# A change to a kernel

A Trainium2 kernel in raw Bass. Each change is traced through the code before it is run; then its result is given, and at the end why.

## The inputs

From the reference program:

~~~python
D_MODEL = 1024
BATCH = 1
SEQ = 256
DEPTH = 4
N_MIXERS = 3
N_A = (DEPTH + 2) // 3
N_B = (DEPTH + 1) // 3
N_C = DEPTH // 3
EPS = 1e-6
GM_CHUNK = 128
GM_GROUPS = 8
GM_INNER = 2 * D_MODEL
GM_GROUP_DIM = GM_INNER // GM_GROUPS
MLA_HEADS = 8
MLA_Q_RANK = D_MODEL // 4
MLA_KV_RANK = D_MODEL // 8
MLA_NOPE = 128
MLA_ROPE = 64
MLA_V = 128
ROPE_THETA = 10000.0
ATTN_BLOCK = 128
HG_HEADS = 8
HG_DK = 128
HG_DV = D_MODEL // HG_HEADS
HG_CHUNK = 64
FF_DIM = 2816
CONV_W = 3
DEPTH_2 = 2
D_MIX = D_MODEL
GROUP_DIM = 64
W_A = D_MIX // 4
W_SSD = D_MIX // 2
W_CONF = D_MIX - W_A - W_SSD
A_CONV = 3
SSD_HEAD_DIM = 64
SSD_HEADS = W_SSD // SSD_HEAD_DIM
SSD_GROUPS = 2
SSD_STATE = 128
SSD_CONV = 4
SSD_CHUNK = 128
SSD_XBC = W_SSD + 2 * SSD_GROUPS * SSD_STATE
CONF_KERNEL = 31
IN_COLS = 3 * W_A + W_SSD + SSD_XBC + SSD_HEADS + 2 * W_CONF
D_FF = ((8 * D_MODEL // 3 + 127) // 128) * 128
N_EXPERTS = 8
TOP_K = 2
D_FF_EXPERT = 7 * D_MODEL // 2
MOE_BLOCK = 128
EPS_2 = 1e-5
def setup_inputs(seed=0):
    out = dict(first_inputs(seed))
    for name, value in second_inputs(seed + 1).items():
        if name != "x":
            out[name + "_2"] = value
    return out
def setup_inputs(seed=0):
    import zlib
    import numpy as np
    out = dict(_drawn_inputs(seed))
    spreads = {}
    factors = {'conf_ln_g_2': 3.507,
     'conf_ln_b_2': 4.223,
     'norm_final_2': 8.125,
     'mla_q_norm_g': 3.006,
     'ssd_norm_w_2': 3.172,
     'norm_ffn_2': 2.934}
    for name, (base, spread) in spreads.items():
        noise = np.random.default_rng([zlib.crc32(name.encode()), seed]).standard_normal(out[name].shape)
        drawn = base * np.exp(spread * noise) if base else spread * noise
        out[name] = __import__('jax').numpy.asarray(drawn.astype(out[name].dtype))
    for name, factor in factors.items():
        out[name] = (out[name] * factor).astype(out[name].dtype)
    return out
~~~

## The kernel

This version passes the check below. Parts that the changes do not touch are left out, as marked.

~~~python
from contextlib import ExitStack
import concourse.bass as bass
from concourse import mybir
import numpy as np
F32 = mybir.dt.float32
I32 = mybir.dt.int32
ALU = mybir.AluOpType
ACT = mybir.ActivationFunctionType
AX_X = mybir.AxisListType.X
P = 128
TOK = 256
D = 1024
KD = D // P
# ... lines 14 to 19 left out
HEADS = 8
Q_RANK, KV_RANK, NOPE, ROPE = 256, 128, 128, 64
ATT_SCALE = float((NOPE + ROPE) ** -0.5)
ROPE_THETA = 10000.0
W_A, W_SSD, W_CONF = 256, 512, 256
SSD_HEADS, SSD_GROUPS = 8, 2
# ... lines 26 to 31 stand in the diff
SLAB_TILES = 16
ADA_SLABS = DEPTH * 6 * D // 256
ADA_ACT = 6
SLABS = {
    "ada": (6 * D // 256, 16), "gm_in": (2 * GM_INNER // 256, 16), "gm_out": (8, 16),
    "mla_a": (3, 16), "mla_qb": (3, 16), "mla_kvb": (1, 16), "mla_o": (4, 16),
# ... lines 38 to 65 left out
def column_layout():
    at, n = {}, 0
    for name, cols in [
# ... lines 69 to 72 left out
        ("ssd_norm", 2 * 4), ("conf_conv", 2 * 2 * 32), ("conf_ln_g", 2 * 2), ("conf_ln_b", 2 * 2),
        ("norm_ffn_2", 2 * KD), ("norm_final_2", KD), ("inv_freq", 1), ("rope_sign", 1),
        ("router", KD * EXPERTS),
    ]:
        at[name] = n
        n += cols
# ... lines 79 to 86 stand in the diff
        self.seen = {}
        self.made = 0
    def tick(self):
        self.made += 1
        return self.sem
    def own(self, eng):
        eng.wait_ge(self.sem, self.made)
    def wait(self, eng, n=1):
        self.seen[eng] = self.seen.get(eng, 0) + n
        eng.wait_ge(self.sem, self.seen[eng])
    def now(self, eng):
        return self.seen.get(eng, 0)
    def skip(self, eng, n):
        self.seen[eng] = self.seen.get(eng, 0) + n
def build(nc, ins, out, stages=STAGES):
    order = program_order(stages)
    first_slab, n = {}, 0
    for sec in order:
        first_slab[sec] = n
        n += SLABS[sec[0]][0]
    with ExitStack() as ctx:
        def sb(name, shape, dt=F32):
            return ctx.enter_context(nc.sbuf_tensor(name, shape, dt))
        def sem(name):
            return ctx.enter_context(nc.semaphore(name))
        ring = sb("ring", [P, RING, SLAB_TILES * P])
        X = sb("X", [P, KD, TOK])
        H = sb("H", [P, KD, TOK])
        T = sb("T", [P, KD, TOK])
        C = sb("C", [P, 4, 2, TOK])
        A = sb("A", [P, 32, TOK])
        B = sb("B", [P, 64, TOK])
# ... lines 119 to 121 left out
        rt = sb("rt", [P, 6, 2, EXPERTS])
        vec = sb("vec", [P, NCOL])
        con = sb("con", [P, NCONST])
        mod = sb("mod", [P, DEPTH * 48])
        cact = sb("cact", [P, KD])
        acol = sb("acol", [P, KD])
        gcol = sb("gcol", [P, KD])
        eps = sb("eps", [P, 2])
# ... lines 130 to 136 stand in the diff
        negm = con[:, CONST["neg"]:CONST["neg"] + P]
        ones = con[:, CONST["ones"]:CONST["ones"] + P]
        ones_wide = con[:, CONST["ones"]:CONST["ones"] + TOK]
        def V(name, i=0, n=1):
            return vec[:, COL[name] + i:COL[name] + i + n]
        def sel(h):
            return con[:, CONST["sel"] + h * P:CONST["sel"] + (h + 1) * P]
        w_ready = [sem(f"w_ready{b}") for b in range(RING)]
        in_ready = Count(sem("in_ready"))
        out_done = sem("out_done")
        slab_done = sem("slab_done")
        pe_done = Count(sem("pe_done"))
        free_act = sem("free_act")
        free_dve = sem("free_dve")
        act_step = Count(sem("act_step"))
        dve_step = Count(sem("dve_step"))
        act_done = Count(sem("act_done"))
        act_pe = Count(sem("act_pe"))
        dve_act = Count(sem("dve_act"))
        dve_pe = Count(sem("dve_pe"))
        h_ready = Count(sem("h_ready"))
        silu_done = Count(sem("silu_done"))
# ... lines 159 to 165 stand in the diff
        ada_sum = sem("ada_sum")
        CREDIT = 4
        freed = {"act": CREDIT, "dve": CREDIT}
        def norm_of(kind, i):
            if kind == "final_1":
                return 0, None, X, COL["final_g"], None, None
            if kind == "final_2":
                return 1, None, H, COL["norm_final_2"], None, None
            if kind in ("hybrid", "swiglu", "moe"):
                return 1, None, H, COL["norm_mix_2" if kind == "hybrid" else "norm_ffn_2"] + i * KD, None, None
            m = i * 48 + (24 if kind == "ffn" else 0)
            return 0, m, H, COL["ffn_g" if kind == "ffn" else "mix_g"] + i * KD, m + KD, m + 2 * KD
        def run(do):
            for kind, i in stages:
                if kind != "ada":
# ... lines 181 to 186 stand in the diff
            n = SLABS[name][0]
            who = {"gm_in": "act", "mla_a": "act", "mla_qb": "act", "mla_kvb": "act", "hg_in": "act",
                   "hy_in": "act"}.get(name, "dve")
            banks = {"ada": 0, "gm_out": 4, "ff_down": 4, "sw_down": 4, "moe_down": 4, "mla_qb": 12,
                     "mla_kvb": 8}.get(name, n)
            return banks, who
        before, total = {}, dict(freed)
# ... lines 194 to 200 left out
        def _(sp):
            sp.dma_start(vec[:, :], ins["vectors"]).then_inc(in_ready.sem, 16)
            sp.dma_start(con[:, :], ins["constants"]).then_inc(in_ready.sem, 16)
            for name, use in order:
                if name.startswith("moe") and use > 0:
                    continue
                n, tiles = SLABS[name]
                g0 = first_slab[(name, use)]
                src = ins["w_" + name]
# ... lines 210 to 229 stand in the diff
                    for b in range(RING):
                        sp.dma_start(ring[:, b, 0:tiles * P], src[use * n + b]).then_inc(w_ready[b], 16)
                    sp.dma_start(X[:, :, :], ins["x"]).then_inc(in_ready.sem, 16)
                    sp.dma_start(wsbs[:, :, :], ins["spatial"]).then_inc(in_ready.sem, 16)
                    sp.dma_start(posi[:, :], ins["positions"]).then_inc(in_ready.sem, 16)
                    s = RING
                rounds = (n - s) // RING
                if rounds > 1:
                    with sp.Fori(0, rounds) as i:
                        for b in range(RING):
                            g = g0 + s + b
                            sp.wait_ge(slab_done, i * RING + (g - RING + 1))
                            sp.dma_start(ring[:, g % RING, 0:tiles * P],
                                         src[i * RING + (use * n + s + b)]).then_inc(w_ready[g % RING], 16)
                    s += rounds * RING
                for t in range(s, n):
                    g = g0 + t
                    sp.wait_ge(slab_done, g - RING + 1)
                    sp.dma_start(ring[:, g % RING, 0:tiles * P], src[use * n + t])\
                      .then_inc(w_ready[g % RING], 16)
            h_ready.wait(sp, h_total)
            sp.dma_start(out, H[:, :, :]).then_inc(out_done, 16)
            sp.wait_ge(out_done, 16)
        @block.tensor
        def _(pe):
            mm = nc.tensor.matmul
            def slab_wait(g, r=0):
                pe.wait_ge(w_ready[g % RING], r * 16 + 16 * (g // RING + 1))
            def banks_back(sec):
                pe.wait_ge(free_act, before[sec]["act"])
                pe.wait_ge(free_dve, before[sec]["dve"])
            def bank_wait(sec, m, r=0):
                _, who = bank_uses(sec[0])
                pe.wait_ge({"act": free_act, "dve": free_dve}[who], r + (before[sec][who] + m - 3))
            def pair(bank, slot, src, n=TOK):
                for j in range(2):
                    for k in range(KD):
                        last = mm(bank[:, j * n:(j + 1) * n], ring[:, slot, k * 256 + j * P:k * 256 + j * P + P],
                                  src[:, k, :], start=(k == 0), stop=(k == KD - 1))
                return last
            def gemm(sec, src, n=TOK, slabs=None):
                g0 = first_slab[sec]
                count = slabs or SLABS[sec[0]][0]
# ... lines 273 to 275 left out
                if rounds > 1:
                    with pe.Fori(0, rounds) as i:
                        for b in range(4):
                            slab_wait(g0 + b, i)
                            bank_wait(sec, b, i * 4)
                            pair(ps[b], (g0 + b) % RING, src, n).then_inc(slab_done, 1)
                    s = rounds * 4
                for t in range(s, count):
                    slab_wait(g0 + t)
                    bank_wait(sec, t)
                    pair(ps[t % 4], (g0 + t) % RING, src, n).then_inc(slab_done, 1)
            def deep_body(sec, src, i, kt, per_tile, r0):
                g0 = first_slab[sec]
                per_slab = kt // per_tile
                s = 0
                for m in range(2):
                    pe.wait_ge(free_dve, i * 2 + r0[0] + (before[sec]["dve"] + m - 1))
                    for j in range(2):
                        for part in range(per_tile):
                            g = g0 + s
                            pe.wait_ge(w_ready[g % RING], i * (16 * per_tile) + r0[1] + 16 * (g // RING + 1))
                            for k in range(per_slab):
                                kk = part * per_slab + k
                                last = mm(ps[m][:, j * TOK:(j + 1) * TOK],
                                          ring[:, g % RING, k * P:(k + 1) * P], src[:, kk, :],
                                          start=(kk == 0), stop=(kk == kt - 1))
                            last.then_inc(slab_done, 1)
                            s += 1
# ... lines 304 to 311 left out
            def norm(_):
                dve_pe.wait(pe)
                stat(ps[4][:, 0:TOK], [T[:, k, :] for k in range(KD)]).then_inc(pe_done.sem, 1)
            def ada(_):
                with pe.Fori(0, ADA_SLABS // 4) as i:
                    for b in range(4):
# ... lines 318 to 321 left out
                        last.then_inc(slab_done, 1)
            def gmlp(i):
# ... lines 324 to 326 left out
                pe.wait_ge(free_act, before[("gm_out", j)]["act"])
# ... lines 328 to 330 left out
                for q in range(KG // 2):
                    act_pe.wait(pe)
                    if q >= 2:
                        act_pe.wait(pe)
# ... lines 335 to 339 left out
                act_pe.wait(pe, 2)
# ... lines 341 to 361 left out
            def mla(i):
# ... lines 363 to 409 left out
                for h in range(HEADS):
# ... lines 411 to 418 left out
                    act_pe.wait(pe, 2 if h else 1)
# ... lines 420 to 424 left out
                act_pe.wait(pe)
                gemm(("mla_o", 0), B[:, 40:48, :])
            def hgrn(i):
# ... lines 428 to 430 left out
                g0 = first_slab[sec] + 12
                for b in range(4):
                    slab_wait(g0 + b)
# ... lines 434 to 439 left out
                    last.then_inc(slab_done, 1)
# ... lines 441 to 457 left out
                pe.wait_ge(free_act, before[("hg_in", 0)]["act"] + 16)
# ... lines 459 to 474 left out
            def hybrid(i):
# ... lines 476 to 482 left out
                act_pe.wait(pe)
# ... lines 484 to 488 left out
                pe.wait_ge(free_act, before[("hy_out", i)]["act"])
                for g in range(SSD_GROUPS):
                    dst = ps[2 + g]
# ... lines 492 to 494 left out
                def spread(h):
                    mm(ps[h % 2][:, 0:TOK], sel(h), B[:, 21, :], start=True, stop=True).then_inc(pe_done.sem, 1)
# ... lines 497 to 517 left out
                act_pe.wait(pe)
                dve_pe.wait(pe)
                gemm(("hy_out", i), B[:, 56:64, :])
            def moe(_):
                h_ready.wait(pe, KD)
                banks_back(("moe_up", 0))
                for t in range(2):
                    for k in range(KD):
# ... lines 526 to 556 stand in the diff
        @block.scalar
        def _(act):
            af = nc.scalar.activation
            def step(ins):
                ins.then_inc(act_step.tick(), 1)
                act_step.own(act)
            def evac(sec, func, dst, count=None, m0=0):
                g0 = first_slab[sec] + m0
                count = count or SLABS[sec[0]][0]
                rounds = count // 4
                s = 0
                if rounds > 1:
                    with act.Fori(0, rounds) as i:
                        for b in range(4):
                            act.wait_ge(slab_done, i * 4 + (g0 + b + 1))
                            af(dst(i * 4 + b), ps[b][:, :], func).then_inc(free_act, 1)
                    s = rounds * 4
                for t in range(s, count):
                    act.wait_ge(slab_done, g0 + t + 1)
                    af(dst(t), ps[t % 4][:, :], func).then_inc(free_act, 1)
# ... lines 577 to 580 left out
            def norm(arg):
                e, shift = arg[0], arg[1]
                pe_done.wait(act)
                root(R[:, 0, :], ps[4][:, 0:TOK], D, e).then_inc(act_done.tick(), 1)
# ... lines 585 to 589 left out
            def ada(_):
                af(cact[:, :], V("c", 0, KD), ACT.Silu).then_inc(act_done.tick(), 1)
                act_done.own(act)
                with act.Fori(0, ADA_SLABS // 4) as i:
                    for b in range(4):
                        act.wait_ge(w_ready[b], i * 16 + 16)
# ... lines 596 to 599 left out
            def gmlp(i):
# ... lines 601 to 604 left out
                root(R[:, 0, :], ps[4][:, 256:512], GM_INNER).then_inc(act_done.tick(), 1)
                dve_act.wait(act)
                for k in range(KG):
                    ins = af(A[:, KG + k, :], A[:, KG + k, :], ACT.Identity,
                             bias=V("gm_ln_b", j * KG + k), scale=V("gm_ln_g", j * KG + k))
                    if k % 2:
                        ins.then_inc(act_pe.tick(), 1)
# ... lines 612 to 616 left out
            def copy_vt(q):
                pe_done.wait(act)
                af(B[:, 16 + 2 * q:18 + 2 * q, :].rearrange("p a t -> p (a t)"), ps[4 + q % 2][:, :],
                   ACT.Copy).then_inc(act_pe.tick(), 1)
            def ffn(i):
                sec = ("ff_up", i)
                g0 = first_slab[sec]
                f0 = before[sec]["dve"]
                def one(m, b, i4):
                    act.wait_ge(slab_done, i4 + (g0 + b + 1))
                    act.wait_ge(free_dve, i4 + (f0 + b))
# ... lines 628 to 632 left out
                    act.wait_ge(free_dve, i4 + (f0 + b + 1))
                    af(C[:, b % 4, 0, :], C[:, b % 4, 0, :], ACT.Silu).then_inc(silu_done.sem, 1)
# ... lines 635 to 639 left out
            def swiglu(_):
                g0 = first_slab[("sw_up", 0)]
                with act.Fori(0, KF // 4) as i:
                    for b in range(4):
                        act.wait_ge(slab_done, i * 4 + (g0 + b + 1))
                        af(C[:, b, 0, :], ps[b][:, 0:TOK], ACT.Silu).then_inc(silu_done.sem, 1)
                for m in range(KF // 4 * 4, KF):
                    act.wait_ge(slab_done, g0 + m + 1)
                    af(C[:, m % 4, 0, :], ps[m % 4][:, 0:TOK], ACT.Silu).then_inc(silu_done.sem, 1)
            def mla(_):
                dve_act.wait(act)
                af(B[:, 60, :], B[:, 60, :], ACT.Sin)
                af(B[:, 61, :], B[:, 61, :], ACT.Sin).then_inc(act_done.tick(), 1)
# ... lines 653 to 655 left out
                root(R[:, 1, :], ps[4][:, 256:512], KV_RANK).then_inc(act_done.tick(), 1)
                g = first_slab[("mla_qb", 0)]
                for m in range(12):
                    if m % 4 == 3:
                        act.wait_ge(slab_done, g + m // 4 + 1)
# ... lines 661 to 669 left out
                for b in range(4):
                    if b == 3:
                        act.wait_ge(slab_done, g + 1)
# ... lines 673 to 676 left out
                for h in range(HEADS):
# ... lines 678 to 681 left out
                    af(s[:, P:384], s[:, P:384], ACT.Exp, bias=small[:, o + 3:o + 4],
                       accum_out=small[:, o + 5:o + 6]).then_inc(act_done.tick(), 1)
# ... lines 684 to 688 left out
                    af(T[:, 4 + 2 * (h % 2):6 + 2 * (h % 2), :].rearrange("p a t -> p (a t)")[:, 0:384],
                       ps[2 + h % 2][:, 0:384], ACT.Copy).then_inc(act_pe.tick(), 1)
                    pe_done.wait(act)
                    af(B[:, 40 + h, :], ps[4 + h % 2][:, 0:TOK], ACT.Copy).then_inc(act_pe.tick(), 1)
            def hgrn(_):
                dve_act.wait(act)
                af(lbs[:, 0:4, :], lbs[:, 0:4, :], ACT.Exp).then_inc(act_done.tick(), 1)
                evac(("hg_in", 0), ACT.Copy, tiles(A), count=12)
                act.wait_ge(free_act, before[("hg_in", 0)]["act"] + 12)
                af(A[:, 8:16, :], A[:, 8:16, :], ACT.Sigmoid).then_inc(act_done.tick(), 1)
                g0 = first_slab[("hg_in", 0)] + 12
                iv = A[:, 24:32, :].rearrange("p (t a) c -> p t (a c)", t=2)
                for b in range(4):
                    act.wait_ge(slab_done, g0 + b + 1)
# ... lines 703 to 705 left out
                af(B[:, 8:16, :], B[:, 8:16, :], ACT.Ln).then_inc(act_done.tick(), 1)
                for _ in LEVELS:
                    dve_act.wait(act)
                    step(af(B[:, 24:32, :], B[:, 24:32, :], ACT.Abs))
                    af(B[:, 24:32, :], B[:, 24:32, :], ACT.Exp, scale=-1.0).then_inc(act_done.tick(), 1)
# ... lines 711 to 719 left out
                ins.then_inc(act_done.tick(), 1)
            def hybrid(i):
# ... lines 722 to 725 left out
                af(small[:, 0:1], V("a_log", i), ACT.Exp).then_inc(act_done.tick(), 1)
                pe_done.wait(act)
                af(B[:, 22:24, :].rearrange("p a t -> p (a t)"), ps[4][:, :], ACT.Copy).then_inc(act_done.tick(), 1)
                dve_act.wait(act)
                af(B[:, 12:20, :], B[:, 4:12, :], ACT.Silu).then_inc(act_pe.tick(), 1)
                af(B[:, 40:44, :], A[:, 6:10, :], ACT.Silu)
                af(A[:, 20:22, :], A[:, 20:22, :], ACT.Sigmoid).then_inc(act_done.tick(), 1)
                pe_done.skip(act, 2)
                for h in range(SSD_HEADS):
                    dve_act.wait(act)
                    m = T[:, 4 + 2 * (h % 2):6 + 2 * (h % 2), :].rearrange("p a t -> p (a t)")[:, 0:384]
                    af(m, m, ACT.Exp).then_inc(act_done.tick(), 1)
                pe_done.skip(act, SSD_HEADS + SSD_HEADS // 2)
                pe_done.wait(act)
                root(B[:, 52:54, :].rearrange("p a t -> p (a t)"), ps[0][:, :], 256, 1).then_inc(act_done.tick(), 1)
                pe_done.skip(act, 1)
                pe_done.wait(act)
                root(R[:, 0, :], ps[1][:, TOK:512], W_CONF, 1).then_inc(act_done.tick(), 1)
                dve_act.wait(act)
                for k in range(2):
                    ins = af(B[:, 62 + k, :], A[:, 2 + k, :], ACT.Silu, bias=V("conf_ln_b", i * 2 + k),
                             scale=V("conf_ln_g", i * 2 + k))
                ins.then_inc(act_pe.tick(), 1)
            def moe(_):
                pe_done.skip(act, 1)
# ... lines 751 to 768 stand in the diff
                 "hybrid": hybrid, "swiglu": swiglu, "moe": moe})
        @block.vector
        def _(dve):
            tt, ts, stt = nc.vector.tensor_tensor, nc.vector.tensor_scalar, nc.vector.scalar_tensor_tensor
            def step(ins):
                ins.then_inc(dve_step.tick(), 1)
                dve_step.own(dve)
            def wide(ap, n):
                return ap.rearrange("p (o t) -> p o t", o=1).to_broadcast([P, n, TOK])
            def residual(sec, per_bank, gated):
                g0 = first_slab[sec]
                for m in range(4):
                    dve.wait_ge(slab_done, g0 + per_bank * (m + 1))
# ... lines 782 to 787 left out
                    else:
                        xs = X[:, 2 * m:2 * m + 2, :].rearrange("p a t -> p (a t)")
                        ins = tt(xs, xs, ps[b][:, :], ALU.add)
                    ins.then_inc(free_dve, 1)
                dve.wait_ge(free_dve, before[sec]["dve"] + 4)
            def norm(arg):
                _, shift, dst, gain, scale, gate = arg
                pe_done.skip(dve, 1)
                tt(T[:, :, :], X[:, :, :], X[:, :, :], ALU.mult).then_inc(dve_pe.tick(), 1)
# ... lines 797 to 800 left out
                act_done.wait(dve)
# ... lines 802 to 814 left out
            def ada(_):
                act_done.wait(dve)
                cs = cact[:, ADA_ACT:KD].rearrange("p (k o) -> p k o", o=1).to_broadcast([P, KD - ADA_ACT, 256])
                with dve.Fori(0, ADA_SLABS // 4) as i:
                    for b in range(4):
                        dve.wait_ge(w_ready[b], i * 16 + 16)
# ... lines 821 to 826 left out
                dve.wait_ge(slab_done, ADA_SLABS)
                step(tt(mod[:, :], ps[4][:, 0:DEPTH * 48], V("ada_b", 0, DEPTH * 48), ALU.add))
            def gmlp(i):
# ... lines 830 to 838 left out
                act_done.wait(dve)
# ... lines 840 to 851 left out
            def ffn(i):
                sec = ("ff_up", i)
                def one(m, b, i4):
# ... lines 855 to 864 left out
                    ins.then_inc(free_dve, 1)
                    dve.wait_ge(free_dve, i4 + (before[sec]["dve"] + b + 1))
                    dve.wait_ge(silu_done.sem, i4 + (silu_done.now(dve) + b + 1))
# ... lines 868 to 876 left out
            def swiglu(_):
                s0 = silu_done.now(dve)
                with dve.Fori(0, KF // 4) as i:
                    for b in range(4):
                        dve.wait_ge(silu_done.sem, i * 4 + (s0 + b + 1))
                        tt(A[:, bass.ds(i * 4 + b, 1), :].rearrange("p a t -> p (a t)"), C[:, b, 0, :],
                           ps[b][:, TOK:512], ALU.mult).then_inc(free_dve, 1)
                for m in range(KF // 4 * 4, KF):
                    dve.wait_ge(silu_done.sem, s0 + m + 1)
# ... lines 886 to 940 left out
            def hgrn(_):
                lb = lbs[:, 0:4, :]
                src = vec[:, COL["hg_lb"]:COL["hg_lb"] + DEPTH * KD].rearrange("p (d k) -> p d k", d=DEPTH)
# ... lines 944 to 967 left out
                def gather(n):
                    pe_done.wait(dve)
                    if n == 0:
                        for b in range(2):
                            ins = nc.vector.tensor_copy(att[:, 4 * b:4 * b + 4, 1, :],
                                                        ps[4 + b][:, :].rearrange("p (h c) -> p h c", c=P))
                        ins.then_inc(dve_pe.tick(), 1)
                        return
                    m = con[:, CONST["mask"] + (n - 1) * P:CONST["mask"] + n * P]
                    m = m.rearrange("p (o c) -> p o c", o=1).to_broadcast([P, 4, P])
                    for b in range(4):
                        ins = tt(T[:, 2 * b:2 * b + 2, :].rearrange("p a (r c) -> p (a r) c", c=P),
                                 ps[4 + b][:, :].rearrange("p (r c) -> p r c", c=P), m, ALU.mult)
                    ins.then_inc(dve_pe.tick(), 1)
                    dve_pe.own(dve)
                    t4 = T[:, :, :].rearrange("p h (r c) -> p h r c", c=P)
                    if n == 1:
                        step(nc.vector.tensor_copy(att[:, :, 0:3:2, :], t4))
                    else:
                        ins = tt(att[:, :, 0:3:2, :], att[:, :, 0:3:2, :], t4, ALU.add)
                        if n == len(LEVELS):
                            ins.then_inc(dve_pe.tick(), 1)
                        else:
                            step(ins)
                for n, L in enumerate(LEVELS):
# ... lines 993 to 996 left out
                    tt(dd.rearrange("p (g l) -> p g l", l=2 * L), bv,
                       bv[:, :, L - 1:L].to_broadcast([P, g, 2 * L]), ALU.subtract).then_inc(dve_act.tick(), 1)
                    if n:
                        gather(n - 1)
                    act_done.wait(dve)
# ... lines 1002 to 1005 left out
                dve.wait_ge(free_act, before[("hg_in", 0)]["act"] + 20)
                tt(B[:, 8:16, :], B[:, 0:8, :], B[:, 0:8, :], ALU.mult).then_inc(dve_pe.tick(), 1)
                pe_done.skip(dve, 5)
                act_done.wait(dve)
# ... lines 1010 to 1029 left out
            def hybrid(i):
                dve.wait_ge(free_act, before[("hy_in", i)]["act"] + SLABS["hy_in"][0])
# ... lines 1032 to 1036 left out
                act_done.wait(dve)
# ... lines 1038 to 1047 left out
                act_done.wait(dve)
                act_done.wait(dve)
# ... lines 1050 to 1064 left out
                for h in range(SSD_HEADS):
# ... lines 1066 to 1070 left out
                    act_done.wait(dve)
# ... lines 1072 to 1087 left out
                act_done.wait(dve)
# ... lines 1089 to 1094 left out
                act_done.wait(dve)
# ... lines 1096 to 1098 left out
            def moe(_):
                lg, eq, one, two, l2, gt = [rt[:, n, :, :] for n in range(6)]
                m1, m2, pick = small[:, 32:34], small[:, 34:36], small[:, 36:38]
                prior = con[:, CONST["prior"]:CONST["prior"] + EXPERTS]
                prior = prior.rearrange("p (o e) -> p o e", o=1).to_broadcast([P, 2, EXPERTS])
                def each(col):
                    return col.rearrange("p (t o) -> p t o", o=1).to_broadcast([P, 2, EXPERTS])
                def best(hot, logits, top):
                    step(nc.vector.tensor_reduce(top, logits, AX_X, ALU.max))
                    step(tt(eq, logits, each(top), ALU.is_equal))
# ... lines 1109 to 1120 stand in the diff
                step(nc.vector.reciprocal(small[:, 42:44], small[:, 42:44]))
# ... lines 1122 to 1151 stand in the diff
            in_ready.wait(dve, 80)
            run({"norm": norm, "ada": ada, "gmlp": gmlp, "ffn": ffn, "mla": mla, "hgrn": hgrn,
                 "hybrid": hybrid, "swiglu": swiglu, "moe": moe})
def columns(v):
    v = np.ascontiguousarray(v).reshape(-1, P)
    return v.T
# ... lines 1158 to 1163 left out
def deep(w, tiles):
    parts = w.shape[0] // P // tiles
    return w.reshape(parts, tiles, P, 8, P).transpose(3, 0, 2, 1, 4).reshape(8 * parts, P, tiles * P)
def lay_out(v):
# ... lines 1168 to 1187 left out
    a["w_ff_up"] = np.concatenate([pairs(gate_and_value(w)) for w in f["ff_w_up"]])
    a["w_ff_down"] = np.concatenate([deep(w, KF // 2) for w in f["ff_w_down"]])
    hy = []
    for w in f["w_in_2"]:
        hy.append(pairs(np.concatenate([w[:, :2304], w[:, 2312:], w[:, 2304:2312], zeros(D, 120), zeros(D, P)], 1)))
    a["w_hy_in"] = np.concatenate(hy)
    a["w_hy_out"] = np.concatenate([pairs(w) for w in f["w_out_2"]])
    a["w_sw_up"] = pairs(gate_and_value(np.concatenate([f["ffn_w_gate_2"][0], f["ffn_w_up_2"][0]], 1)))
# ... lines 1196 to 1202 stand in the diff
        rows = [w] if b is None else [w, b[None]]
        w = np.concatenate(rows)
        return w.reshape(w.shape[0], tiles, P).transpose(2, 1, 0).reshape(P, -1)
    def padded(x):
        return np.concatenate([x, zeros(P - SSD_HEADS)]).reshape(P, 1)
    ff = []
    for w, b in zip(f["ff_conv_w"], f["ff_conv_b"]):
        w = np.concatenate([w, b[None]]).reshape(4, 2, KF, P).transpose(3, 2, 1, 0)
        ff.append(w.reshape(P, KF * 8))
    vectors = {
# ... lines 1213 to 1226 left out
        "inv_freq": np.concatenate([freq, freq, zeros(64)]).reshape(P, 1),
        "rope_sign": np.concatenate([-np.ones(half), np.ones(half), np.zeros(64)]).astype(np.float32).reshape(P, 1),
        "router": f["moe_router_2"][0].reshape(KD, P, EXPERTS).transpose(1, 0, 2).reshape(P, KD * EXPERTS),
    }
    assert [(n, COL[n]) for n in vectors] == list(COL.items())
    a["vectors"] = np.concatenate(list(vectors.values()), 1)
    s, t = np.arange(P)[:, None], np.arange(P)[None, :]
# ... lines 1234 to 1240 stand in the diff
    a["spatial"] = np.concatenate([ws, bs], 2).transpose(1, 0, 2)
    a["x"] = f["x"][0].reshape(TOK, KD, P).transpose(2, 1, 0)
    a["positions"] = np.broadcast_to(f["positions"][0], (P, TOK))
    return {k: np.ascontiguousarray(x) for k, x in a.items()}
def kernel(**inputs):
# ... lines 1246 to 1251 left out
    ins = {k: nc.dram_tensor(k, x.shape, _mybir.dt.from_np(x.dtype), kind="ExternalInput").ap()
           for k, x in arrays.items()}
# ... lines 1254 to 1256 left out
    got = r.results[0]["out"]
    return _np.ascontiguousarray(got.transpose(2, 1, 0)).reshape(1, TOK, D)
~~~

## The check

Each version is built for the chip and then run in the instruction-level simulator with its race detector on. The run must end, and the outputs must be finite and agree with the reference within bounds. A version can fail by a data race, a semaphore race, a deadlock, NaN or inf, wrong values, a read of memory that it has not written, or a refusal by the build. The simulator fills memory that was never written with NaN and refuses most reads of bytes that still belong to an earlier tile.

## Change 1, to the kernel above

~~~diff
--- before.py
+++ after.py
@@ -26,6 +26,8 @@
 CONF_KERNEL = 31
 EXPERTS, EF = 8, 3584
 KE = EF // P
+SLOTS = P
+PASSES = EXPERTS + (2 * TOK) // (SLOTS + 1)
 LEVELS = [128, 64, 32, 16, 8, 4, 2, 1]
 NEG = -1e30
 RING = 4
@@ -79,8 +81,8 @@
     return at, n
 COL, NCOL = column_layout()
 CONST = {"mask": 0, "ident": 8 * P, "tri": 9 * P, "neg": 10 * P, "ones": 11 * P, "sel": 13 * P,
-         "prior": 21 * P}
-NCONST = 21 * P + 8
+         "iota": 21 * P, "prior": 22 * P, "expert": 22 * P + 8}
+NCONST = 22 * P + 16
 class Count:
     def __init__(self, sem):
         self.sem = sem
@@ -130,7 +132,9 @@
         wsbs = sb("wsbs", [P, 2, 2 * GM_GROUPS * P])
         small = sb("small", [P, 64])
         lbs = sb("lbs", [P, 6, KD])
-        GB = sb("GB", [P, EXPERTS, TOK])
+        passes = sb("passes", [P, 3, 2, PASSES + 1])
+        plan = sb("plan", [P, PASSES + 1])
+        plan_i = sb("plan_i", [P, PASSES + 1], I32)
         ps = [ctx.enter_context(nc.psum_tensor(f"ps{i}", [P, 512], F32)) for i in range(8)]
         ident = con[:, CONST["ident"]:CONST["ident"] + P]
         tri = con[:, CONST["tri"]:CONST["tri"] + P]
@@ -159,7 +163,11 @@
         g_ready = Count(sem("g_ready"))
         act_conv = sem("act_conv")
         conv_step = sem("conv_step")
-        moe_sum = sem("moe_sum")
+        plan_ready = sem("plan_ready")
+        dve_moe = sem("dve_moe")
+        pe_moe = sem("pe_moe")
+        act_moe = sem("act_moe")
+        dve_add = sem("dve_add")
         eps_ready = sem("eps_ready")
         ada_scaled = sem("ada_scaled")
         ada_own = sem("ada_own")
@@ -181,6 +189,13 @@
                     do["norm"](norm_of(kind, i))
                 if not kind.startswith("final"):
                     do[kind](i)
+        h_tok = B[:, 8:16, :].rearrange("p (t a) c -> p t (a c)", t=2)
+        hg = B[:, 16:20, :].rearrange("p a (r c) -> p (a r) c", c=SLOTS)
+        place, gplace, gplace_t = B[:, 20, :], B[:, 21, :], B[:, 22, :]
+        y_slot = B[:, 24:28, :].rearrange("p a c -> p (a c)")
+        nu, nd = SLABS["moe_up"][0], SLABS["moe_down"][0]
+        SPP = nu + nd
+        EV_PE, EV_ACT, EV_ADD = 6, 4, 4
         h_total = KD * sum(norm_of(kind, i)[2] is H for kind, i in stages if kind != "ada")
         block = ctx.enter_context(nc.Block())
         def bank_uses(name):
@@ -210,20 +225,22 @@
                 if name == "moe_down":
                     continue
                 if name == "moe_up":
-                    per_e = n + SLABS["moe_down"][0]
-                    nd, td = SLABS["moe_down"]
-                    with sp.Fori(0, EXPERTS) as e:
-                        with sp.Fori(0, n // RING) as i:
+                    td = SLABS["moe_down"][1]
+                    sp.wait_ge(plan_ready, 1)
+                    count = sp.value_load(plan_i[0:1, PASSES:PASSES + 1], min_val=EXPERTS, max_val=PASSES)
+                    with sp.Fori(0, count) as p:
+                        e = sp.value_load(plan_i[0:1, bass.ds(p, 1)], min_val=0, max_val=EXPERTS - 1)
+                        with sp.Fori(0, nu // RING) as i:
                             for b in range(RING):
-                                sp.wait_ge(slab_done, e * per_e + i * RING + (g0 + b - RING + 1))
+                                sp.wait_ge(slab_done, p * SPP + i * RING + (g0 + b - RING + 1))
                                 sp.dma_start(ring[:, (g0 + b) % RING, 0:tiles * P],
-                                             src[e * n + i * RING + b]).then_inc(w_ready[(g0 + b) % RING], 16)
+                                             src[e * nu + i * RING + b]).then_inc(w_ready[(g0 + b) % RING], 16)
                         with sp.Fori(0, nd // RING) as i:
                             for b in range(RING):
-                                sp.wait_ge(slab_done, e * per_e + i * RING + (g0 + n + b - RING + 1))
-                                sp.dma_start(ring[:, (g0 + n + b) % RING, 0:td * P],
+                                sp.wait_ge(slab_done, p * SPP + i * RING + (g0 + nu + b - RING + 1))
+                                sp.dma_start(ring[:, (g0 + nu + b) % RING, 0:td * P],
                                              ins["w_moe_down"][e * nd + i * RING + b])\
-                                  .then_inc(w_ready[(g0 + n + b) % RING], 16)
+                                  .then_inc(w_ready[(g0 + nu + b) % RING], 16)
                     continue
                 s = 0
                 if g0 == 0:
@@ -526,31 +543,69 @@
                         last = mm(ps[4][:, t * 8:(t + 1) * 8], H[:, k, t * P:(t + 1) * P],
                                   V("router", k * EXPERTS, EXPERTS), start=(k == 0), stop=(k == KD - 1))
                 last.then_inc(pe_done.sem, 1)
+                for t in range(2):
+                    for k in range(KD):
+                        last = nc.tensor.transpose(ps[2 * t + k // 4][:, (k % 4) * P:(k % 4 + 1) * P],
+                                                   H[:, k, t * P:(t + 1) * P], ident)
+                last.then_inc(pe_done.sem, 1)
                 dve_pe.wait(pe)
-                for t in range(2):
-                    last = nc.tensor.transpose(ps[5][:, t * P:(t + 1) * P], B[:, 0, t * P:(t + 1) * P], ident)
-                last.then_inc(pe_done.sem, 1)
+                chosen = [passes[:, 0, t, 0:EXPERTS] for t in range(2)]
+                mm(ps[6][:, 0:8], tri, chosen[0], start=True, stop=True)
+                mm(ps[6][:, 8:16], ones, chosen[0], start=True, stop=False)
+                mm(ps[6][:, 8:16], tri, chosen[1], start=False, stop=True)
+                mm(ps[6][:, 16:24], ones, chosen[0], start=True, stop=False)
+                mm(ps[6][:, 16:24], ones, chosen[1], start=False, stop=True).then_inc(pe_done.sem, 1)
                 act_pe.wait(pe)
-                for e in range(EXPERTS):
-                    last = mm(ps[4 + e // 2][:, (e % 2) * TOK:(e % 2 + 1) * TOK], sel(e), B[:, 1, :],
-                              start=True, stop=True)
-                last.then_inc(pe_done.sem, 1)
-                nu, nd = SLABS["moe_up"][0], SLABS["moe_down"][0]
+                pe.wait_ge(dve_moe, 1)
+                def gather():
+                    for k in range(KD):
+                        for t in range(2):
+                            last = mm(ps[6 + k // 4][:, (k % 4) * SLOTS:(k % 4 + 1) * SLOTS],
+                                      h_tok[:, t, k * P:(k + 1) * P], place[:, t * SLOTS:(t + 1) * SLOTS],
+                                      start=(t == 0), stop=(t == 1))
+                    last.then_inc(pe_moe, 1)
+                gather()
                 up, down = ("moe_up", 0), ("moe_down", 0)
-                per_e = (nu + 4)
-                per_w = (nu + nd) // RING
-                gu = first_slab[up]
-                with pe.Fori(0, EXPERTS) as e:
+                gu, gd, f0 = first_slab[up], first_slab[down], before[up]["dve"]
+                pe.wait_ge(plan_ready, 1)
+                count = pe.value_load(plan_i[0:1, PASSES:PASSES + 1], min_val=EXPERTS, max_val=PASSES)
+                with pe.Fori(0, count) as p:
                     with pe.Fori(0, nu // 4) as i:
-                        pe.wait_ge(free_dve, e * per_e + before[up]["dve"])
+                        pe.wait_ge(act_moe, p * EV_ACT + 1)
                         for b in range(4):
                             pe.wait_ge(w_ready[(gu + b) % RING],
-                                       e * (16 * per_w) + i * 16 + 16 * ((gu + b) // RING + 1))
-                            pe.wait_ge(free_dve, e * per_e + i * 4 + (before[up]["dve"] + b - 3))
-                            pair(ps[b], (gu + b) % RING, H).then_inc(slab_done, 1)
-                    with pe.Fori(0, 2) as i:
-                        pe.wait_ge(free_dve, e * per_e + before[down]["dve"])
-                        deep_body(down, A, i, KE, 2, (e * per_e, e * (16 * per_w)))
+                                       p * (16 * SPP // RING) + i * 16 + 16 * ((gu + b) // RING + 1))
+                            pe.wait_ge(free_dve, p * nu + i * 4 + (f0 + b - 3))
+                            pair(ps[b], (gu + b) % RING, hg, SLOTS).then_inc(slab_done, 1)
+                    pe.wait_ge(free_dve, p * nu + (f0 + nu))
+                    pe.wait_ge(dve_moe, p + 2)
+                    pe.wait_ge(dve_add, p * EV_ADD + 1)
+                    gather()
+                    for t in range(2):
+                        last = nc.tensor.transpose(ps[5][:, 256 + t * P:256 + (t + 1) * P],
+                                                   gplace[:, t * SLOTS:(t + 1) * SLOTS], ident)
+                    last.then_inc(pe_moe, 1)
+                    for q in range(4):
+                        if q == 2:
+                            pe.wait_ge(act_moe, p * EV_ACT + 3)
+                        for part in range(4):
+                            g = gd + 4 * q + part
+                            pe.wait_ge(w_ready[g % RING], p * (16 * SPP // RING) + 16 * (g // RING + 1))
+                            for k in range(KE // 4):
+                                kk = part * (KE // 4) + k
+                                last = mm(ps[4 + q // 2][:, (q % 2) * 256:(q % 2 + 1) * 256], A[:, kk, 0:SLOTS],
+                                          ring[:, g % RING, k * 256:(k + 1) * 256],
+                                          start=(kk == 0), stop=(kk == KE - 1))
+                            last.then_inc(slab_done, 1)
+                    pe.wait_ge(act_moe, p * EV_ACT + 5)
+                    for m in range(4):
+                        if m >= 2:
+                            pe.wait_ge(dve_add, p * EV_ADD + m)
+                        for j in range(2):
+                            o = (2 * m + j) * P
+                            last = mm(ps[6 + m % 2][:, j * TOK:(j + 1) * TOK], y_slot[:, o:o + P], gplace_t,
+                                      start=True, stop=True)
+                        last.then_inc(pe_moe, 1)
             in_ready.wait(pe, 80)
             run({"norm": norm, "ada": ada, "gmlp": gmlp, "ffn": ffn, "mla": mla, "hgrn": hgrn,
                  "hybrid": hybrid, "swiglu": swiglu, "moe": moe})
@@ -751,18 +806,31 @@
                 dve_act.wait(act)
                 af(small[:, 40:42], small[:, 38:40], ACT.Exp).then_inc(act_done.tick(), 1)
                 pe_done.wait(act)
-                af(B[:, 1, :], ps[5][:, 0:TOK], ACT.Copy).then_inc(act_pe.tick(), 1)
-                pe_done.wait(act)
-                for b in range(4):
-                    ins = af(GB[:, 2 * b:2 * b + 2, :].rearrange("p a t -> p (a t)"), ps[4 + b][:, :], ACT.Copy)
-                ins.then_inc(act_done.tick(), 1)
-                nu, nd = SLABS["moe_up"][0], SLABS["moe_down"][0]
+                for n in range(4):
+                    ins = af(B[:, 8 + 2 * n:10 + 2 * n, :].rearrange("p a t -> p (a t)"), ps[n][:, :], ACT.Copy)
+                ins.then_inc(act_pe.tick(), 1)
+                def copy_gathered():
+                    for n in range(2):
+                        ins = af(B[:, 16 + 2 * n:18 + 2 * n, :].rearrange("p a t -> p (a t)"), ps[6 + n][:, :],
+                                 ACT.Copy)
+                    ins.then_inc(act_moe, 1)
+                act.wait_ge(pe_moe, 1)
+                copy_gathered()
                 g0 = first_slab[("moe_up", 0)]
-                with act.Fori(0, EXPERTS) as e:
+                act.wait_ge(plan_ready, 1)
+                count = act.value_load(plan_i[0:1, PASSES:PASSES + 1], min_val=EXPERTS, max_val=PASSES)
+                with act.Fori(0, count) as p:
                     with act.Fori(0, nu // 4) as i:
                         for b in range(4):
-                            act.wait_ge(slab_done, e * (nu + nd) + i * 4 + (g0 + b + 1))
-                            af(C[:, b, 0, :], ps[b][:, 0:TOK], ACT.Silu).then_inc(silu_done.sem, 1)
+                            act.wait_ge(slab_done, p * SPP + i * 4 + (g0 + b + 1))
+                            af(C[:, b, 0, 0:SLOTS], ps[b][:, 0:SLOTS], ACT.Silu).then_inc(silu_done.sem, 1)
+                    act.wait_ge(pe_moe, p * EV_PE + 2)
+                    copy_gathered()
+                    act.wait_ge(pe_moe, p * EV_PE + 3)
+                    af(gplace_t, ps[5][:, 256:512], ACT.Copy).then_inc(act_moe, 1)
+                    for n in range(2):
+                        act.wait_ge(slab_done, p * SPP + (g0 + nu + 8 * (n + 1)))
+                        af(y_slot[:, n * 512:(n + 1) * 512], ps[4 + n][:, :], ACT.Copy).then_inc(act_moe, 1)
             in_ready.wait(act, 80)
             act.wait_ge(eps_ready, 2)
             run({"norm": norm, "ada": ada, "gmlp": gmlp, "ffn": ffn, "mla": mla, "hgrn": hgrn,
@@ -1109,12 +1177,14 @@
                     step(tt(eq, eq, prior, ALU.mult))
                     step(nc.vector.tensor_reduce(pick, eq, AX_X, ALU.max))
                     step(tt(hot, eq, each(pick), ALU.is_equal))
-                nc.vector.memset(B[:, 0, :], 0.0)
+                step(nc.vector.memset(passes[:, :, :, :], 0.0))
                 pe_done.wait(dve)
                 step(nc.vector.tensor_copy(lg, ps[4][:, 0:16].rearrange("p (t e) -> p t e", t=2)))
                 best(one, lg, m1)
                 step(stt(out=l2, in0=one, scalar=NEG, in1=lg, op0=ALU.mult, op1=ALU.add))
                 best(two, l2, m2)
+                chosen, place_no, gate = [passes[:, n, :, 0:EXPERTS] for n in range(3)]
+                tt(chosen, one, two, ALU.add).then_inc(dve_pe.tick(), 1)
                 tt(small[:, 38:40], m2, m1, ALU.subtract).then_inc(dve_act.tick(), 1)
                 act_done.wait(dve)
                 step(ts(small[:, 42:44], small[:, 40:42], 1.0, None, ALU.add))
@@ -1122,30 +1192,55 @@
                 step(tt(small[:, 44:46], small[:, 40:42], small[:, 42:44], ALU.mult))
                 tt(one, one, each(small[:, 42:44]), ALU.mult)
                 step(tt(two, two, each(small[:, 44:46]), ALU.mult))
-                tt(B[:, 0, :].rearrange("p (t c) -> p t c", t=2)[:, :, 0:EXPERTS], one, two, ALU.add)\
-                    .then_inc(dve_pe.tick(), 1)
-                pe_done.skip(dve, 2)
-                act_done.wait(dve)
-                nu, nd = SLABS["moe_up"][0], SLABS["moe_down"][0]
+                step(tt(gate, one, two, ALU.add))
+                pe_done.wait(dve, 2)
+                ts(place_no, ps[6][:, 0:16].rearrange("p (t e) -> p t e", t=2), 1.0, None, ALU.subtract)
+                over, nth, hot = l2[:, 0, :], l2[:, 1, :], eq[:, 0, :]
+                step(ts(over, ps[6][:, 16:24], SLOTS + 0.5, None, ALU.is_gt))
+                step(nc.vector.tensor_tensor_scan(nth, ones[:, 0:EXPERTS], over, 0.0, ALU.mult, ALU.add))
+                experts = con[:, CONST["expert"]:CONST["expert"] + EXPERTS]
+                nc.vector.tensor_copy(plan[:, 0:EXPERTS], experts)
+                ts(plan[:, PASSES:PASSES + 1], nth[:, EXPERTS - 1:EXPERTS], float(EXPERTS), None, ALU.add)
+                for j in range(PASSES - EXPERTS):
+                    step(stt(out=hot, in0=nth, scalar=float(j + 1), in1=over, op0=ALU.is_equal, op1=ALU.mult))
+                    o = EXPERTS + j
+                    for n in range(3):
+                        step(tt(lg, passes[:, n, :, 0:EXPERTS],
+                                hot.rearrange("p (t e) -> p t e", t=1).to_broadcast([P, 2, EXPERTS]), ALU.mult))
+                        step(nc.vector.tensor_reduce(passes[:, n, :, o:o + 1].rearrange("p t o -> p (t o)"), lg,
+                                                     AX_X, ALU.add))
+                    ts(passes[:, 1, :, o:o + 1], passes[:, 1, :, o:o + 1], float(SLOTS), None, ALU.subtract)
+                    step(tt(lg[:, 0, :], experts, hot, ALU.mult))
+                    step(nc.vector.tensor_reduce(plan[:, o:o + 1], lg[:, 0, :], AX_X, ALU.add))
+                nc.vector.tensor_copy(plan_i[:, :], plan[:, :]).then_inc(plan_ready, 1)
+                iota = con[:, CONST["iota"]:CONST["iota"] + SLOTS]
+                def put(dst, what, at):
+                    for t in range(2):
+                        ins = ts(dst[:, t * SLOTS:(t + 1) * SLOTS], iota, passes[:, 1, t, at],
+                                 passes[:, what, t, at], ALU.is_equal, ALU.mult)
+                    return ins
+                put(place, 0, slice(0, 1)).then_inc(dve_moe, 1)
                 f0, s0 = before[("moe_up", 0)]["dve"], silu_done.now(dve)
-                g0 = first_slab[("moe_down", 0)]
-                with dve.Fori(0, EXPERTS) as e:
+                dve.wait_ge(plan_ready, 1)
+                count = dve.value_load(plan_i[0:1, PASSES:PASSES + 1], min_val=EXPERTS, max_val=PASSES)
+                with dve.Fori(0, count) as p:
+                    dve.wait_ge(pe_moe, p * EV_PE + 1)
+                    put(gplace, 2, bass.ds(p, 1))
+                    put(place, 0, bass.ds(p + 1, 1)).then_inc(dve_moe, 1)
                     with dve.Fori(0, nu // 4) as i:
                         for b in range(4):
-                            dve.wait_ge(silu_done.sem, e * nu + i * 4 + (s0 + b + 1))
-                            tt(A[:, bass.ds(i * 4 + b, 1), :].rearrange("p a t -> p (a t)"), C[:, b, 0, :],
-                               ps[b][:, TOK:512], ALU.mult).then_inc(free_dve, 1)
+                            dve.wait_ge(silu_done.sem, p * nu + i * 4 + (s0 + b + 1))
+                            tt(A[:, bass.ds(i * 4 + b, 1), 0:SLOTS].rearrange("p a t -> p (a t)"),
+                               C[:, b, 0, 0:SLOTS], ps[b][:, SLOTS:2 * SLOTS], ALU.mult).then_inc(free_dve, 1)
+                    dve.wait_ge(dve_add, p * EV_ADD + 1)
                     for m in range(4):
-                        dve.wait_ge(slab_done, e * (nu + nd) + (g0 + 4 * (m + 1)))
-                        t = T[:, 2 * m:2 * m + 2, :]
-                        tt(t, ps[m % 2][:, :].rearrange("p (a t) -> p a t", a=2),
-                           GB[:, bass.ds(e, 1), :].to_broadcast([P, 2, TOK]), ALU.mult).then_inc(free_dve, 1)
-                        dve.wait_ge(free_dve, e * (nu + 4) + (f0 + nu + m + 1))
-                        ins = tt(X[:, 2 * m:2 * m + 2, :], X[:, 2 * m:2 * m + 2, :], t, ALU.add)
-                    ins.then_inc(moe_sum, 1)
-                dve.wait_ge(moe_sum, EXPERTS)
+                        dve.wait_ge(pe_moe, p * EV_PE + 4 + m)
+                        xs = X[:, 2 * m:2 * m + 2, :].rearrange("p a t -> p (a t)")
+                        tt(xs, xs, ps[6 + m % 2][:, :], ALU.add).then_inc(dve_add, 1)
+                dve.wait_ge(dve_add, count * EV_ADD + 1)
             nc.vector.memset(eps[:, 0:1], EPS).then_inc(eps_ready, 1)
             nc.vector.memset(eps[:, 1:2], EPS_2).then_inc(eps_ready, 1)
+            nc.vector.memset(small[:, 47:48], 0.0).then_inc(dve_add, 1)
             for b in range(CREDIT):
                 nc.vector.memset(small[:, 48 + b:49 + b], 0.0).then_inc(free_act, 1)
                 nc.vector.memset(small[:, 56 + b:57 + b], 0.0).then_inc(free_dve, 1)
@@ -1196,7 +1291,8 @@
     a["w_sw_down"] = deep(f["ffn_w_down_2"][0], KF // 2)
     a["w_moe_up"] = np.concatenate([pairs(gate_and_value(np.concatenate([g, u], 1)))
                                     for g, u in zip(f["moe_w_gate_2"][0], f["moe_w_up_2"][0])])
-    a["w_moe_down"] = np.concatenate([deep(w, KE // 2) for w in f["moe_w_down_2"][0]])
+    a["w_moe_down"] = np.concatenate([w.reshape(4, KE // 4, P, 4, 256).transpose(3, 0, 2, 1, 4)
+                                      .reshape(16, P, KE // 4 * 256) for w in f["moe_w_down_2"][0]])
     freq = (ROPE_THETA ** (-np.arange(0, ROPE, 2, dtype=np.float32) / ROPE)).astype(np.float32)
     half = ROPE // 2
     def taps(w, b, tiles):
@@ -1234,7 +1330,9 @@
     blocks = [(s // (2 * L) == t // (2 * L)) & (s // L % 2 == 0) & (t // L % 2 == 1) for L in LEVELS[1:]]
     blocks += [s == t, s == t, s <= t, np.where(t <= s, 0.0, NEG), np.ones((P, TOK))]
     blocks += [np.broadcast_to(s == e, (P, P)) for e in range(8)]
+    blocks += [np.broadcast_to(np.arange(P), (P, P))]
     blocks += [np.broadcast_to(EXPERTS - np.arange(EXPERTS), (P, EXPERTS))]
+    blocks += [np.broadcast_to(np.arange(EXPERTS), (P, EXPERTS))]
     a["constants"] = np.concatenate([b.astype(np.float32) for b in blocks], 1)
     ws = f["gm_w_s"].transpose(0, 3, 1, 2).reshape(2, P, GM_GROUPS * P)
     bs = np.broadcast_to(f["gm_b_s"].reshape(2, 1, GM_GROUPS * P), (2, P, GM_GROUPS * P))
~~~

### Trace

1. Hunks in order:
 - Constants: `SLOTS` = 128 and `PASSES` = 8 + 512//129 = 11. The constants table gains an "iota" and an "expert" block.
 - Buffers: `GB` goes; `passes` [P,3,2,12], `plan` and `plan_i` [P,12] come in.
 - Semaphores: `moe_sum` goes; `plan_ready`, `dve_moe`, `pe_moe`, `act_moe`, `dve_add` come in.
 - Views on B 8:28; `SPP`, `EV_PE`=6, `EV_ACT`=4, `EV_ADD`=4.
 - SP: a loop over `count` passes, with the expert number loaded from `plan_i`.
 - PE moe: transposes of H to ps[0..3], counts in ps[6], gathers in ps[6..7], up on ps[0..3], down on ps[4..5], scatter on ps[6..7].
 - ACT moe: token copies, gathered copies, Silu, `gplace_t`, `y_slot`.
 - DVE moe: routing plan, placement matrices, products, sums into X; a memset credits `dve_add` once.
 - Host: new `w_moe_down` layout and two constant blocks.

2. Plan arithmetic. Four experts above 128 would need 516 assignments, and only 512 exist, so three spare passes suffice; no expert exceeds 256 tokens, so two passes per expert suffice. `tri` is s <= t, so ps[6][:,0:8] is an inclusive count; columns 8:16 add the total of the first half. Subtracting 1.0 gives slots from 0. A spare pass subtracts 128 from the chosen column's slot. Unchosen tokens are zeroed by the multiply in `put`. The `p + 1` read reaches at most column 11, which the stepped memset zeroed. The indices hold.

3. DVE chains. Is anything read before completion? `place_no` is followed by `step(ts(over...` and another step before it is used. The `plan[:, 0:EXPERTS]` and count writes are followed by stepped instructions in the three spare trips, ahead of `tensor_copy(plan_i...)`. The subtraction of `SLOTS` is followed by two steps. The value loads on SP, PE, ACT and DVE each follow `plan_ready` >= 1, so `plan_i` is complete.

4. PSUM groups in ps[6]. The group at 8:16 opens after 0:8 has closed, and 16:24 opens after 8:16 has closed. The Trainium skill's PSUM page says `first_mm` clears bits and not data, so the finished columns survive. The first gather overwrites ps[6] only after `pe.wait_ge(dve_moe, 1)`, which follows DVE's reads of it. Closed.

5. `pe_moe`: the initial gather makes 1; pass p makes 6p+2 (gather), 6p+3 (transposes), 6p+4 to 6p+7 (scatter). Pass 0 gives 2..7, pass 5 gives 32..37, pass 10 gives 62..67. DVE's `p * EV_PE + 1` therefore sees the preceding scatter before rewriting `gplace`, and the preceding gather before rewriting `place`. ACT's +2 and +3 match their producers.

6. `act_moe`: 1 at first, then 4p+2 (`hg`), 4p+3 (`gplace_t`), 4p+4 and 4p+5 (`y_slot`). May q=2 overwrite ps[5] while `gplace_t` is being copied? `act_moe` >= 4p+3 precedes it. May the next pass overwrite ps[4] or ps[5]? `act_moe` >= 4p+5 was awaited before the scatter. The up phase at `p * EV_ACT + 1` sees the previous pass complete, including `hg`.

7. `dve_add`: one credit, then 4 per pass. The gather in pass p waits for 4p+1, so ps[6..7] have been read; m=2 waits for 4p+2 and m=3 for 4p+3, matching adds 0 and 1. DVE ends on `count * EV_ADD + 1`. Closed.

8. Slabs. `SPP` = 28 + 16 = 44 and each ring slot gets 11 loads a pass, so `16 * SPP // RING` = 176. The down slabs 4q+part run 0..15; ACT waits for 8 and 16 of them. Host columns are grouped in 256s over four K parts of seven tiles, matching `kk`. `free_dve` rises by 28 a pass, and the b-3 offset fits four credits.

9. The `Count` semaphores, which Python counts per engine. Call `pe_done` b on entry to moe. PE increments it three times: the router's `last.then_inc`, the transposes' `last.then_inc`, and the last matmul of the counts in ps[6]. PE leaves it at b+3.
 DVE: `pe_done.wait(dve)`, then `pe_done.wait(dve, 2)`: b+3, balanced.
 ACT: `pe_done.skip(act, 1)`, then one `pe_done.wait(act)` for the H transposes: b+2. The diff removed the second `pe_done.wait(act)`, which stood before the `GB` copies, and the rest of ACT's moe waits on `pe_moe`, `slab_done` and `plan_ready`, none of which alters `seen`. In the old code PE made three increments and ACT counted three.
 `act_done` loses one tick and one wait together; `act_pe` and `dve_pe` each keep one tick and one wait. Only ACT's count of `pe_done` is one short.

10. Does a later ACT user of `pe_done` exist? `norm_of` has a "final_2" case writing H, and SP stores H at the end. A norm after moe runs ACT's `pe_done.wait(act)` and then `root(R[:, 0, :], ps[4][:, 0:TOK], D, e)`. The stage list is not printed, but the second model's final norm belongs after its last FFN. The wait asks for b+3, reached before the pass loop began. The norm's own statistic, `stat(ps[4][:, 0:TOK], ...).then_inc(pe_done.sem, 1)`, makes b+4.

11. Does anything else order the read after the statistic? ACT's last prior wait is on `slab_done` for the second `y_slot` copy. PE still has to do the scatter, DVE the four adds and the square into T, and only then does PE pass `dve_pe.wait(pe)` and write ps[4]. Nothing makes ACT wait for that, and nothing makes PE wait for ACT's `root`: PE's last wait on ACT is `act_moe` 4p+5, before `root` in ACT's queue. ACT's read and PE's write of ps[4][:, 0:256] are unordered. The Trainium skill says unsynchronised access to a PSUM bank must be guarded by semaphore.
 What ACT finds there is the last pass's expert output for slots. A square root of a negative entry could give NaN, or finite wrong scales; both follow from the same early read.

12. Weighing. The new pass loop's counters close. The one short count of `pe_done` on ACT is present on every schedule and leaves the final norm's bank-4 read unordered against the PE's write. The forecast is a data race on ps[4], with bad values in the normalised output as its consequence if the race were not reported. A semaphore race is less apt, since PE alone raises `pe_done` and its values are in order.

Verdict before the run: it fails with a data race (chance of passing: 5 in 100).

### Result

The version was refused by the build.

~~~text
AssertionError: Valid range for Sqrt on the Scalar Engine is [0.0, 3.32306998946229e35], got -0.009347017
~~~

## Trying a fix

Step 9 of the trace found this fault and steps 10 and 11 its effect: `seen` for ACT on `pe_done` stays at b+2, so the final norm's `root` reads old `ps[4]`, and Sqrt gets -0.009347017, outside [0.0, 3.32306998946229e35]. ACT must also count the third increment.

~~~diff
--- before.py
+++ after.py
@@ -810,4 +810,5 @@
                     ins = af(B[:, 8 + 2 * n:10 + 2 * n, :].rearrange("p a t -> p (a t)"), ps[n][:, :], ACT.Copy)
                 ins.then_inc(act_pe.tick(), 1)
+                pe_done.skip(act, 1)
                 def copy_gathered():
                     for n in range(2):
~~~

The skip brings ACT to b+3 without adding a wait, so no deadlock can come from it. The wait for the transposes still asks for b+2, and the final norm's wait asks for b+4, which only its own `stat` matmul supplies. The sum of squares is then complete and not negative. The remaining risk is a fault after the norm or wrong values in the routing, which the stopped run never compared; the counters of the pass loop close on recount. Chance of passing: 88 in 100.

The patched version passed the check.

The patched version passed, which confirms that counting the third increment on ACT removes the refusal; it was not run on a chip. The patch cures the fault for the check. It adds no wait of its own and keeps every part of the change. The reason given before the run, that a skip adds no wait and so cannot bring a deadlock, is too broad: a skip raises the count that the next wait asks for. Here no deadlock follows because the norm's own `stat` raises `pe_done` to b+4. Raising the existing `pe_done.skip(act, 1)` to 2 would also bring ACT to b+3, but ACT would then await b+3 instead of b+2 before its token copies, which need only the transposes.

## Why change 1 failed

The rule is in `Count.wait`: it adds to the engine's `seen` and waits for that total, so an engine that waits on the semaphore again must first have accounted for each increment made before the one it now needs, by a wait or by a skip, even one whose data it never uses.

Before the change, ACT's second `pe_done.wait(act)`, in front of the `GB` copies, accounted for the third increment. The next norm's wait then asked for its own statistic, and `root` received a finished sum of squares, which cannot be negative. The body of `root` is not printed, and the message names no instruction; but the patch alters only ACT's later waits on `pe_done`, and the norm's is likely the next of them.

On a chip. ACT's read and PE's write of ps[4][:, 0:256] are unordered there too. The build refuses this version, so no program exists and nothing reaches a chip.

The trace in hindsight. Steps 9 to 11 reached the cause: the short count and the early read of ps[4]. Step 12 went wrong in ranking the symptom: "The forecast is a data race on ps[4], with bad values in the normalised output as its consequence if the race were not reported." It assumed without checking that the race report comes before any effect of the stale data. Step 11 already had the contrary fact, "A square root of a negative entry could give NaN". Read early, ps[4] gives `Sqrt` signed data, and an operand check at that instruction can fire before a race is reported. The exact range check on `Sqrt` is not in the printed code; that signed values can stand in ps[4] at the early read is.

Step 12's ranking of a semaphore race as less apt is not contradicted: no run shows one, and PE alone raises `pe_done`. The other counters, in steps 5 to 8, are not contradicted by the patched version.

To carry over. When a change removes a wait on a counter whose expected value is kept per engine, recount increments against waits and skips on every engine, then follow the next wait on that counter. Ask also what the too-early instruction does with the old bytes: signed data into a `Sqrt` can stop the run before a race is reported.
